# A change to a kernel

A Trainium2 kernel in Tile for eight cores. Each change is traced through the code before it is run; then its result is given, and at the end why.

## The inputs

From the reference program:

~~~python
D_MODEL = 2048
BATCH = 1
SEQ = 256
DEPTH = 1
A_HEADS = 8
A_HEAD_DIM = 128
A_WIDTH = A_HEADS * A_HEAD_DIM
MOBA_BLOCK = 256
MOBA_TOPK = 3
MOBA_Q_CHUNK = 16
ROPE_THETA = 500000.0
ROPE_DIM = A_HEAD_DIM // 4
R_HEADS = 8
R_KEY_DIM = 128
R_VAL_DIM = 128
R_KWIDTH = R_HEADS * R_KEY_DIM
R_VWIDTH = R_HEADS * R_VAL_DIM
R_CHUNK = 64
N_BRANCH = 2
D_FF = 4 * D_MODEL
D_IN = 3 * A_WIDTH + 2 * R_KWIDTH + 2 * R_VWIDTH + N_BRANCH * D_MODEL
EPS = 1e-6
kernel_name = "hybrid_moba_hgrn2_gated_merge_block"
_drawn_inputs = setup_float32
def setup_float32(seed: int = 0) -> dict:
    key = jax.random.key(0)
    ks = jax.random.split(key, 16)
    f32 = jnp.float32
    def nrm(k, shape, fan_in):
        return jax.random.normal(k, shape, f32) * (fan_in ** -0.5)
    def gain(k, shape):
        return 1.0 + 0.02 * jax.random.normal(k, shape, f32)
    return {
        "x": jax.random.normal(ks[0], (BATCH, SEQ, D_MODEL), f32),
        "w_in": nrm(ks[1], (DEPTH, D_MODEL, D_IN), D_MODEL),
        "b_gate": 0.02 * jax.random.normal(ks[2], (DEPTH, N_BRANCH, D_MODEL), f32),
        "attn_norm_g": gain(ks[3], (DEPTH, D_MODEL)),
        "q_norm_g": gain(ks[4], (DEPTH, A_HEAD_DIM)),
        "k_norm_g": gain(ks[5], (DEPTH, A_HEAD_DIM)),
        "hgrn_lb_logits": 0.5 * jax.random.normal(ks[6], (DEPTH + 1, R_KWIDTH), f32),
        "hgrn_out_norm_g": gain(ks[7], (DEPTH, R_VAL_DIM)),
        "w_up_a": nrm(ks[8], (DEPTH, A_WIDTH, D_MODEL), A_WIDTH),
        "w_up_r": nrm(ks[9], (DEPTH, R_VWIDTH, D_MODEL), R_VWIDTH),
        "w_out": nrm(ks[10], (DEPTH, D_MODEL, D_MODEL), D_MODEL),
        "mlp_norm_g": gain(ks[11], (DEPTH, D_MODEL)),
        "w_mlp1": nrm(ks[12], (DEPTH, D_MODEL, D_FF), D_MODEL),
        "w_mlp2": nrm(ks[13], (DEPTH, D_FF, D_MODEL), D_FF),
    }
def setup_float32(seed=0):
    import zlib
    import numpy as np
    out = dict(_drawn_inputs(seed))
    spreads = {}
    factors = {'b_gate': 8.0,
     'attn_norm_g': 7.369,
     'q_norm_g': 8.0,
     'k_norm_g': 8.0,
     'hgrn_lb_logits': 2.976,
     'hgrn_out_norm_g': 31.956,
     'mlp_norm_g': 9.127}
    for name, (base, spread) in spreads.items():
        noise = np.random.default_rng([zlib.crc32(name.encode()), seed]).standard_normal(out[name].shape)
        drawn = base * np.exp(spread * noise) if base else spread * noise
        out[name] = jnp.asarray(drawn.astype(out[name].dtype))
    for name, factor in factors.items():
        out[name] = (out[name] * factor).astype(out[name].dtype)
    return out
def setup_inputs():
    return {k: jnp.asarray(v).astype(jnp.bfloat16) for k, v in setup_float32(0).items()}
~~~

## The kernel

This version passes the check below.

~~~python
import numpy as np
import concourse.bass as bass
from concourse import mybir
from concourse.libnrt import PhysicalAddress, logical_to_physical_core_id
from concourse.replica_groups import get_dma_mask_from_physical
BF = mybir.dt.bfloat16
F32 = mybir.dt.float32
U8 = mybir.dt.uint8
ACT = mybir.ActivationFunctionType
ALU = mybir.AluOpType
AX = mybir.AxisListType
EPS = 1e-6
CORES = ("core_a", "core_b", "hbm")
def input_shard_spec():
    return {
        "w_up_a": (None, None, CORES),
        "w_up_r": (None, None, CORES),
        "w_out": (None, None, CORES),
        "w_mlp1": (None, None, CORES),
        "b_gate": (None, None, CORES),
        "mlp_norm_g": (None, CORES),
        "hgrn_lb_logits": (None, CORES),
    }
P2, P3, P4, P5, P6 = 31.8, 39.0, 45.4, 51.0, 67.8
LEVELS = ((23.0, 24.4, 25.0), (23.7, 25.0, 25.9), (25.1, 26.1, 26.6), (25.8, 26.7, 27.3),
          (26.7, 27.6, 28.3), (27.6, 28.2, 29.0), (28.4, 29.1, 29.9), (29.2, 29.8, 0))
LOADS_C = (18.6, 19.6)
LOADS_G = (22.4, 23.1, 24.6, 25.3)
LOADS_GATE = ((26.2, 27.6), (29.4, 31.0))
LOADS_UP = (34.2, 36.8)
LOADS_OUT = (38.8, 41.8)
LOADS_XO = 43.0
LOADS_W1 = ((43.8, 0, 0), (47.4, 0, 1), (51.4, 1, 0), (52.6, 1, 1), (54.0, 2, 0), (55.5, 2, 1), (57.0, 3, 0), (58.5, 3, 1))
LOADS_W2L = ((60.0, 0, 0), (61.5, 0, 1), (63.0, 1, 0), (64.5, 1, 1), (66.0, 2, 0), (67.5, 2, 1))
LOADS_W2G = ((69.2, 0), (70.8, 1))
def _tables():
    pos = np.arange(256, dtype=np.float32)
    inv = (500000.0 ** (-np.arange(0, 32, 2, dtype=np.float32) / 32)).astype(np.float32)
    ang = pos[:, None] * inv[None, :]
    cos = np.cos(ang).astype(np.float32).reshape(2, 128, 16)
    sin = np.sin(ang).astype(np.float32).reshape(2, 128, 16)
    rope = np.concatenate([cos, cos, -sin, sin], axis=2).transpose(1, 0, 2)
    s = np.arange(128)[:, None]
    t = np.arange(128)[None, :]
    masks = np.zeros((128, 8, 128), np.uint8)
    for l in range(7):
        c = 1 << l
        masks[:, l] = (s // (2 * c) == t // (2 * c)) & ((s // c) % 2 == 0) & ((t // c) % 2 == 1)
    masks[:, 7] = s == t
    return np.ascontiguousarray(rope), masks
def _after(tc, later, first):
    tc.add_manual_dep(
        later.ins, first.ins.name,
        mybir.DependencyInfo(mybir.DependencyClass.Sync, mybir.DependencyReason.DATA),
        reason="a load issued behind an exchange",
    )
def kernel(tc, ins, outs):
    nc = tc.nc
    out = outs[0]
    V, S, G, T = nc.vector, nc.scalar, nc.gpsimd, nc.tensor
    rope_np, masks_np = _tables()
    rope_d = nc.inline_tensor(rope_np)
    masks_d = nc.inline_tensor(masks_np)
    steps = []
    def at(place):
        def add(fn):
            steps.append((place, len(steps), fn))
            return fn
        return add
    last = {}
    def mm(*args, **kw):
        last["pe"] = T.matmul(*args, **kw)
    def paced(place, *loads):
        def run():
            for load in loads:
                _after(tc, load(), last["pe"])
        steps.append((place, len(steps), run))
    def mms(place, calls, each, size=4):
        for i in range(0, len(calls), size):
            def run(part=calls[i:i + size]):
                for args, kw in part:
                    mm(*args(), **kw)
            steps.append((place + i * each, len(steps), run))
    ET = mybir.EngineType
    with tc.manual_schedule(engines={ET.PE, ET.DVE, ET.Activation, ET.Pool, ET.SP}), \
         tc.sbuf_pool(name="cst", bufs=1) as cst, \
         tc.sbuf_pool(name="wts", bufs=1) as wts, \
         tc.sbuf_pool(name="act", bufs=1) as act, \
         tc.sbuf_pool(name="rot", bufs=2) as rot, \
         tc.psum_pool(name="pmm", bufs=4) as pmm, \
         tc.psum_pool(name="psm", bufs=4) as psm:
        def sb(name, shape, dt=BF, pool=None, **kw):
            return (pool or act).tile(shape, dt, name=name, **kw)
        def mm_bank(name, shape):
            return pmm.tile(shape, F32, name=name, tag="mm")
        def sm_bank(name, shape, dt=F32):
            return psm.tile(shape, dt, name=name, tag="sm")
        e1 = [sb(f"e1_{b}", [128, 256]) for b in range(2)]
        r1 = [sb(f"r1_{b}", [128, 8, 256]) for b in range(2)]
        e2 = [sb(f"e2_{h}", [128, 2, 128]) for h in range(2)]
        r2 = [sb(f"r2_{h}", [128, 8, 2, 128]) for h in range(2)]
        e3 = [sb(f"e3_{h}", [128, 2, 128]) for h in range(2)]
        r3 = [sb(f"r3_{h}", [128, 8, 2, 128]) for h in range(2)]
        eq = sb("eq", [128, 2], F32)
        rq = sb("rq", [128, 8, 2], F32)
        eu = sb("eu", [128, 2, 256])
        ru = sb("ru", [128, 8, 2, 256])
        r4 = [sb(f"r4_{h}", [128, 8, 256]) for h in range(2)]
        r5 = [sb(f"r5_{h}", [128, 8, 256]) for h in range(2)]
        rA = sb("rA", [128, 2, 256], F32)
        rB = sb("rB", [128, 2, 258], F32)
        rC = sb("rC", [128, 2, 2, 128])
        shared = [rA, rB, rC] + r1 + r2 + r3 + [rq, ru] + r4 + r5
        with tc.collective(replica_groups=[list(range(8))], shared_outs=[t[:] for t in shared], sems=len(shared)) as cc:
            sem_of = {id(t): cc.sems[i] for i, t in enumerate(shared)}
            def pair_swap(dst, src):
                for arm in tc.SwitchCoreId([mybir.EngineType.Pool], n=128):
                    even = arm.logical - arm.logical % 2
                    n = 0
                    for head in range(2):
                        to = PhysicalAddress.from_phys(logical_to_physical_core_id(even + head, arm.node_id_4), node_id=arm.node_id_4)
                        mask = get_dma_mask_from_physical(arm.pa.phys, to.phys)
                        n += mask.bit_count()
                        cc.remote_dma(dst[:, arm.logical % 2], src[:, head], remote_sem=sem_of[id(dst)],
                                      pid=to.pnc, routing_id=to.rid, dma_engine_mask=mask)
                cc.wait_inc(sem_of[id(dst)], n, acquire=[dst[:]])
            def gather(dst, src, pat="R p a t -> S p R a t"):
                n = cc.remote_dma_broadcast_einops(dst[:], src[:], remote_sem=sem_of[id(dst)], repeat=pat)
                cc.wait_inc(sem_of[id(dst)], n, acquire=[dst[:]])
            warm = sb("warm", [128, 256])
            V.memset(warm[:], 0.0)
            vec = sb("vec", [25, 128], pool=cst)
            vec2 = sb("vec2", [2, 128], pool=cst)
            nc.scalar.dma_start(out=vec[0:16, :], in_=ins["attn_norm_g"][0, :].rearrange("(k p) -> k p", p=128))
            x = [sb(f"xin{h}", [128, 2048], tag=f"xe{h}") for h in range(2)]
            for c in range(2):
                for h in range(2):
                    nc.sync.dma_start(out=x[h][:, c * 1024:(c + 1) * 1024], in_=ins["x"][0, h * 128:(h + 1) * 128, c * 1024:(c + 1) * 1024])
            pid = nc.sync.partition_id()
            ident = sb("ident", [128, 128], pool=cst)
            G.memset(ident[:], 1.0)
            G.affine_select(out=ident[:], in_=ident[:], compare_op=ALU.is_equal, fill=0.0, base=0, pattern=[[-1, 128]], channel_multiplier=1)
            nc.gpsimd.dma_start(out=vec[16:20, :], in_=ins["b_gate"][0].rearrange("b (k p) -> (b k) p", p=128))
            nc.gpsimd.dma_start(out=vec[20:22, :], in_=ins["hgrn_lb_logits"][:, :])
            nc.gpsimd.dma_start(out=vec[22:23, :], in_=ins["q_norm_g"][:, :])
            nc.gpsimd.dma_start(out=vec[23:24, :], in_=ins["k_norm_g"][:, :])
            nc.gpsimd.dma_start(out=vec[24:25, :], in_=ins["hgrn_out_norm_g"][:, :])
            nc.gpsimd.dma_start(out=vec2[:], in_=ins["mlp_norm_g"][0, :].rearrange("(k p) -> k p", p=128))
            masks = sb("masks", [128, 8, 128], U8, pool=cst)
            nc.gpsimd.dma_start(out=masks[:], in_=masks_d[:, :, :])
            rope = sb("rope", [128, 2, 64], F32, pool=cst)
            nc.gpsimd.dma_start(out=rope[:], in_=rope_d[:, :, :])
            identf = sb("identf", [128, 128], F32, pool=cst)
            G.tensor_copy(identf[:], ident[:])
            mhalf = sb("mhalf", [128, 4], F32, pool=cst)
            G.memset(mhalf[:], -0.5)
            ones_f = sb("ones_f", [128, 128], F32, pool=cst)
            G.memset(ones_f[:], 1.0)
            AT = sb("AT", [128, 2, 128])
            G.memset(AT[:], 0.0)
            causal = sb("causal", [128, 128], pool=cst)
            G.memset(causal[:], 0.0)
            G.affine_select(out=causal[:], in_=causal[:], compare_op=ALU.is_ge, fill=-1e30, base=0, pattern=[[-1, 128]], channel_multiplier=1)
            def rsqrt(dst, src, mult, n):
                G.tensor_scalar(dst, src, mult, EPS, ALU.mult, ALU.add)
                G.tensor_tensor(dst, dst, mhalf[:, 0:n], ALU.pow)
            win = ins["w_in"]
            par = pid % 2
            def load_in(dst, col, width, a=0, n=16):
                return nc.sync.dma_start(out=dst[:, a:a + n, :], in_=win[0, a * 128:(a + n) * 128, bass.ds(pid * width + col, width)].rearrange("(k p) c -> p k c", p=128))
            def load_pair(dst, even_col, odd_col, a):
                c = pid * 128 + even_col + par * (odd_col - 128 - even_col)
                return nc.sync.dma_start(out=dst[:, a * 8:a * 8 + 8, :], in_=win[0, a * 1024:(a + 1) * 1024, bass.ds(c, 256)].rearrange("(k p) c -> p k c", p=128))
            def load_k(dst, src, a, n=8):
                return nc.sync.dma_start(out=dst[:, a * n:a * n + n, :], in_=src[a * n * 128:(a + 1) * n * 128, :].rearrange("(k p) c -> p k c", p=128))
            wA = sb("wA", [128, 16, 256], pool=wts, tag="w8_0")
            wB = sb("wB", [128, 16, 256], pool=wts, tag="w8_1")
            wC = sb("wC", [128, 16, 256], pool=wts, tag="wig")
            wG = sb("wG", [128, 16, 128], pool=wts)
            wg = [sb(f"wg{b}", [128, 16, 256], pool=wts, tag=f"w8_{2 + b}") for b in range(2)]
            for a in range(2):
                load_pair(wA, 4096, 3072, a)
            for a in range(2):
                load_pair(wB, 0, 1024, a)
            xo = sb("xo", [128, 2, 256])
            wupt = sb("wupt", [128, 2, 8, 256], pool=wts, tag="wup")
            wo = sb("wo", [128, 16, 256], pool=wts)
            w1 = [sb(f"w1_{i}", [128, 16, 256], pool=wts) for i in range(2)]
            up_names = ("w_up_a", "w_up_r")
            def load_up(b):
                return nc.sync.dma_start(out=wupt[:, b], in_=ins[up_names[b]][0].rearrange("(k p) c -> p k c", p=128))
            def load_xo():
                return nc.sync.dma_start(out=xo[:], in_=ins["x"][0, :, bass.ds(pid * 256, 256)].rearrange("(h p) c -> p h c", p=128))
            def load_w1(i, a):
                return load_k(w1[i], ins["w_mlp1"][0, :, i * 256:(i + 1) * 256], a)
            for a in range(2):
                paced(LOADS_C[a], lambda a=a: load_pair(wC, 5120, 2048, a))
            for q in range(4):
                paced(LOADS_G[q], lambda q=q: load_in(wG, 6144, 128, q * 4, 4))
            for b in range(2):
                for a in range(2):
                    paced(LOADS_GATE[b][a], lambda b=b, a=a: load_in(wg[1 - b], (9216, 7168)[b], 256, a * 8, 8))
            for b in range(2):
                paced(LOADS_UP[b], lambda b=b: load_up(b))
                paced(LOADS_OUT[b], lambda b=b: load_k(wo, ins["w_out"][0], b))
            paced(LOADS_XO, load_xo)
            def _():
                pwm = mm_bank("pwm", [128, 256])
                for i in range(14):
                    T.matmul(pwm[:], warm[:, 0:128], warm[:], start=True, stop=True)
            at(9.1)(_)
            banks = {}
            col = sb("col", [128, 32], F32, pool=cst)
            @at(12.3)
            def _():
                pv = sm_bank("pv", [128, 16], BF)
                T.transpose(pv[:], vec[0:16, :], ident[0:16, 0:16])
                V.tensor_copy(col[:, 0:16], pv[:])
            hT = sb("hT", [128, 16, 256])
            ss = sb("ss", [128, 2, 2], F32)
            rs = sb("rs", [128, 2], F32)
            rsh = sb("rsh", [128, 2], F32)
            rs2 = sb("rs2", [128, 2], F32)
            junk = [sb(f"junk{i}", [128, 1032 if i == 1 else 1024], tag=f"j{i}")[:, 0:1024] for i in range(4)]
            hT_place = {(0, 0): 12.7, (0, 1): 13.4, (1, 0): 14.2, (1, 1): 15.0}
            def turn(c, h):
                m = 5 if c == 0 else 6
                k0 = c * 8
                pt = sm_bank("pt", [128, m, 128], BF)
                pu = pmm.tile([128, 8 - m, 128], BF, name="pt2", tag="mm")
                for k in range(8):
                    T.transpose(pt[:, k, :] if k < m else pu[:, k - m, :], x[h][:, (k0 + k) * 128:(k0 + k + 1) * 128], ident[:])
                V.tensor_tensor(hT[:, k0:k0 + m, h * 128:(h + 1) * 128], pt[:],
                                col[:, k0:k0 + m].unsqueeze(2).to_broadcast([128, m, 128]), ALU.mult)
                for k in range(m, 8):
                    S.activation(hT[:, k0 + k, h * 128:(h + 1) * 128], pu[:, k - m, :], ACT.Copy, scale=col[:, k0 + k:k0 + k + 1])
            for (c, h), p in hT_place.items():
                at(p)(lambda c=c, h=h: turn(c, h))
            @at(11.6)
            def _():
                for h in range(2):
                    S.activation(junk[h], x[h][:, 0:1024], ACT.Square, accum_out=ss[:, h, 0:1])
            dg = sb("dg", [128, 2, 128], F32, tag="tgt10")
            @at(16.5)
            def _():
                S.activation(junk[2], x[0][:, 1024:2048], ACT.Square, accum_out=ss[:, 0, 1:2])
                V.scalar_tensor_tensor(junk[3], x[1][:, 1024:2048], 1.0, x[1][:, 1024:2048], ALU.mult, ALU.mult, accum_out=ss[:, 1, 1:2])
                G.tensor_tensor(rs[:], ss[:, :, 0], ss[:, :, 1], ALU.add)
                rsqrt(rs[:], rs[:], 1.0 / 2048, 2)
            @at(19.0)
            def _():
                for h in range(2):
                    V.tensor_scalar(dg[:, h, :], identf[:], rs[:, h:h + 1], None, ALU.mult)
                G.tensor_scalar(rsh[:], rs[:], 0.5, 0.0, ALU.mult, ALU.add)
                G.tensor_tensor(rs2[:], rs[:], rs[:], ALU.mult)
                G.tensor_scalar(rs2[:], rs2[:], 1.0 / 128, 0.0, ALU.mult, ALU.add)
            RB = sb("RB", [128, 256], F32)
            @at(20.0)
            def _():
                prb = sm_bank("prb", [128, 2, 128])
                for h in range(2):
                    T.matmul(prb[:, h, :], ones_f[:], dg[:, h, :], start=True, stop=True)
                S.copy(RB[:], prb[:].rearrange("p h t -> p (h t)"))
            hb = sb("hb", [128, 4], F32, pool=cst)
            lb = sb("lb", [128, 4], F32, pool=cst)
            gains = sb("gains", [128, 3, 128], F32, pool=cst)
            @at(20.05)
            def _():
                pv2 = sm_bank("pv2", [128, 25], BF)
                T.transpose(pv2[:], vec[:], ident[0:25, 0:25])
                banks["pv2"] = pv2
            @at(21.5)
            def _():
                pg = sm_bank("pg", [128, 3, 128])
                for j in range(3):
                    T.matmul(pg[:, j, :], ident[0:25, 22 + j:23 + j].to_broadcast([25, 128]), vec[:], start=True, stop=True)
                banks["pg"] = pg
            @at(20.95)
            def _():
                V.tensor_copy(col[:, 16:25], banks["pv2"][:, 16:25])
                V.tensor_tensor(lb[:, 3:4], col[:, 20:21], col[:, 21:22], ALU.subtract)
                S.activation(lb[:, 3:4], lb[:, 3:4], ACT.Tanh, scale=0.5)
                V.tensor_scalar(hb[:], col[:, 16:20], 0.5, None, ALU.mult)
                V.tensor_scalar(lb[:, 0:1], lb[:, 3:4], 0.25, 0.75, ALU.mult, ALU.add)
                V.tensor_scalar(lb[:, 1:2], lb[:, 3:4], -0.25, 0.25, ALU.mult, ALU.add)
                V.tensor_scalar(lb[:, 2:3], lb[:, 3:4], 0.25, -0.25, ALU.mult, ALU.add)
            @at(25.9)
            def _():
                S.copy(gains[:, 0:2, :], banks["pg"][:, 0:2, :])
                S.activation(gains[:, 2, :], banks["pg"][:, 2, :], ACT.Copy, scale=0.25)
            mg = sb("mg", [128, 2], F32, pool=cst)
            @at(P2 + 1.0)
            def _():
                pv3 = sm_bank("pv3", [128, 2], BF)
                T.transpose(pv3[:], vec2[:], ident[0:2, 0:2])
                V.tensor_copy(mg[:], pv3[:])
            def proj_calls(w, c0, ps, t0=0, n=256, ks=range(16)):
                return [((lambda k=k: (ps(), w[:, k, c0:c0 + 128], hT[:, k, t0:t0 + n])), dict(start=(k == 0), stop=(k == 15))) for k in ks]
            def tok_calls(w, ps, h):
                return [((lambda k=k: (ps(), hT[:, k, h * 128:(h + 1) * 128], w[:, k, :])), dict(start=(k == 0), stop=(k == 15))) for k in range(16)]
            def open_bank(place, key, shape):
                at(place)(lambda: banks.__setitem__(key, mm_bank(key, shape)))
            def bank(key):
                return lambda: banks[key][:]
            sA = sb("sA", [128, 2, 256], F32, tag="j0")
            sB = sb("sB", [128, 2, 258], F32, tag="j1")
            sC = sb("sC", [128, 2, 2, 128], tag="j2")
            for a in range(2):
                open_bank(15.4, f"pA{a}", [128, 256])
                mms(15.5 + a * 1.05, proj_calls(wA, a * 128, bank(f"pA{a}"), ks=range(8)), 0.131)
                mms(17.6 + a * 1.05, proj_calls(wA, a * 128, bank(f"pA{a}"), ks=range(8, 16)), 0.131)
                @at(18.4 + a * 1.05)
                def _(a=a):
                    S.copy(sA[:, a, :], banks[f"pA{a}"][:])
            @at(19.6)
            def _():
                pair_swap(rA, sA)
            for h in range(2):
                open_bank(19.45 + h * 2.65, f"pB{h}", [128, 2, 128])
                mms(19.5 + h * 2.65, tok_calls(wB, bank(f"pB{h}"), h), 0.135)
                def evac(h=h):
                    pB = banks[f"pB{h}"]
                    dst = sB[:, :, h * 128:(h + 1) * 128]
                    if h == 0:
                        S.copy(dst, pB[:])
                    else:
                        V.tensor_copy(dst, pB[:])
                    for a in range(2):
                        jk = sb("jk", [128, 128], pool=rot)
                        S.activation(jk[:], pB[:, a, :], ACT.Square, accum_out=sB[:, a, 256 + h:257 + h])
                at((22.4, 24.45)[h])(evac)
            @at(24.6)
            def _():
                pair_swap(rB, sB)
            for h in range(2):
                open_bank(24.35 + h * 2.65, f"pC{h}", [128, 2, 128])
                mms(24.4 + h * 2.65, tok_calls(wC, bank(f"pC{h}"), h), 0.16)
                @at(26.9 + h * 2.75)
                def _(h=h):
                    S.activation(sC[:, :, h, :], banks[f"pC{h}"][:], ACT.Copy, scale=rs[:, h:h + 1])
            @at(29.7)
            def _():
                pair_swap(rC, sC)
            tg = sb("tg", [128, 2, 128], F32)
            gg = sb("gg", [128, 2, 128], F32)
            for h in range(2):
                open_bank(29.65 + h * 1.1, f"pG{h}", [128, 128])
                mms(29.7 + h * 1.1, tok_calls(wG, bank(f"pG{h}"), h), 0.07)
                @at(31.2 + h * 0.7)
                def _(h=h):
                    S.activation(tg[:, h, :], banks[f"pG{h}"][:], ACT.Tanh, scale=rsh[:, h:h + 1])
                    V.scalar_tensor_tensor(gg[:, h, :], tg[:, h, :], 1.0, gains[:, 2, :], ALU.add, ALU.mult)
            f = sb("f", [128, 256], F32)
            KS = sb("KS", [128, 256], F32)
            Q = sb("Q", [128, 256], F32)
            QP = sb("QP", [128, 256], F32)
            tq = sb("tq", [128, 256], F32, tag="tgt11")
            tf = sb("tf", [128, 256], F32, tag="tgt00")
            QKd = sb("QKd", [128, 2, 256])
            tots = sb("tots", [128, 256], F32, tag="tgt01")
            AT7 = sb("AT7", [128, 128])
            masks_v = masks[:]
            @at(21.4)
            def _():
                V.tensor_tensor(rA[:, 0, :], rA[:, 0, :], RB[:], ALU.mult)
                S.activation(tf[:], rA[:, 0, :], ACT.Tanh, scale=0.5)
                V.tensor_tensor(rA[:, 1, :], rA[:, 1, :], RB[:], ALU.mult)
                S.activation(tq[:], rA[:, 1, :], ACT.Tanh, scale=0.5)
                G.tensor_scalar(KS[:], tf[:], lb[:, 2:3], lb[:, 1:2], ALU.mult, ALU.add)
                V.tensor_scalar(f[:], tf[:], lb[:, 1:2], lb[:, 0:1], ALU.mult, ALU.add)
                V.scalar_tensor_tensor(Q[:], tq[:], 1.0, rA[:, 1, :], ALU.add, ALU.mult)
                V.tensor_tensor(QP[:], Q[:], f[:], ALU.mult)
                G.tensor_copy(QKd[:, 0, :], Q[:])
            @at(21.45)
            def _():
                G.tensor_scalar(QKd[:, 1, :], tf[:], lb[:, 2:3], lb[:, 1:2], ALU.mult, ALU.add)
            @at(25.0)
            def _():
                pd = sm_bank("pd", [128, 2, 128])
                for h in range(2):
                    T.matmul(pd[:, h, :], QKd[:, 1, h * 128:(h + 1) * 128], QKd[:, 0, h * 128:(h + 1) * 128], start=True, stop=True)
                banks["pd"] = pd
            at(25.8)(lambda: V.copy_predicated(AT[:], masks[:, 7:8, :].to_broadcast([128, 2, 128]), banks["pd"][:]))
            def tot(l):
                if l == 0:
                    return f[:].rearrange("p (b w) -> p b w", w=2)
                n = 256 >> l
                o = 256 - 2 * n
                return tots[:, o:o + n].rearrange("p (b w) -> p b w", w=2)
            def v4(t, c):
                return t[:].rearrange("p (b w c) -> p b w c", w=2, c=c)
            def level(l, place):
                c = 1 << l
                nb = 128 // c
                X = {}
                def copies():
                    X[0] = sb("X", [128, 256], pool=rot, tag="X", bufs=4)
                    S.copy(v4(X[0], c)[:, :, 0, :], v4(KS, c)[:, :, 0, :])
                    S.copy(v4(X[0], c)[:, :, 1, :], v4(QP, c)[:, :, 1, :])
                def grow():
                    t = tot(l)
                    V.tensor_tensor(v4(KS, c)[:, :, 0, :], v4(KS, c)[:, :, 0, :], t[:, :, 1:2].to_broadcast([128, nb, c]), ALU.mult)
                    V.tensor_tensor(v4(QP, c)[:, :, 1, :], v4(QP, c)[:, :, 1, :], t[:, :, 0:1].to_broadcast([128, nb, c]), ALU.mult)
                    if l < 6:
                        V.tensor_tensor(tot(l + 1).rearrange("p b w -> p (b w)"), t[:, :, 0], t[:, :, 1], ALU.mult)
                def product():
                    if l == 7:
                        p = sm_bank("pa7", [128, 128])
                        T.matmul(p[:], X[0][:, 0:128], X[0][:, 128:256], start=True, stop=True)
                        S.copy(AT7[:], p[:])
                        return
                    p = sm_bank("pa", [128, 2, 64])
                    for h in range(2):
                        T.matmul(p[:, h, :], X[0][:, h * 128:(h + 1) * 128],
                                 X[0][:, h * 128:(h + 1) * 128].rearrange("p (b w c) -> p b w c", w=2, c=c)[:, :, 1, :], start=True, stop=True)
                    X[1] = p
                def merge():
                    def hi(ap):
                        return ap.rearrange("p h (b w c) -> p h b w c", w=2, c=c)[:, :, :, 1, :]
                    nbh = nb // 2
                    V.copy_predicated(
                        hi(AT[:]), hi(masks[:, l:l + 1, :].to_broadcast([128, 2, 128])),
                        X[1][:].rearrange("p h (b c) -> p h b c", c=c))
                at(place[0])(copies)
                if l < 7:
                    at(place[0] + 0.1)(grow)
                    at(place[2])(merge)
                at(place[1])(product)
            for l, place in enumerate(LEVELS):
                level(l, place)
            scale = 128 ** -0.5
            qg = sb("qg", [128, 2, 2, 128], F32)
            rqk = sb("rqk", [128, 2, 2], F32)
            sqr = sb("sqr", [128, 2], F32)
            nsq = sb("nsq", [128, 2], F32)
            ra = sb("ra", [128, 2, 2, 32], F32)
            rb = sb("rb", [128, 2, 2, 32], F32)
            dgk = sb("dgk", [128, 2, 128], F32, tag="tgt10")
            qkT = sb("qkT", [128, 2, 256], F32)
            @at(26.6)
            def _():
                V.tensor_tensor(qg[:], rB[:, :, 0:256].rearrange("p j (h d) -> p j h d", h=2), gains[:, 0:2, :].unsqueeze(2).to_broadcast([128, 2, 2, 128]), ALU.mult)
            def tab(lo, n):
                return rope[:, :, lo:lo + n].unsqueeze(1).to_broadcast([128, 2, 2, n])
            @at(26.3)
            def _():
                G.tensor_tensor(rqk[:], rB[:, :, 256:258], rs2[:].unsqueeze(1).to_broadcast([128, 2, 2]), ALU.mult)
                rsqrt(rqk[:].rearrange("p j h -> p (j h)"), rqk[:].rearrange("p j h -> p (j h)"), 1.0, 4)
                G.tensor_tensor(rqk[:], rqk[:], rs[:].unsqueeze(1).to_broadcast([128, 2, 2]), ALU.mult)
                G.tensor_scalar(sqr[:], rqk[:, 0, :], scale, 0.0, ALU.mult, ALU.add)
            @at(27.1)
            def _():
                V.tensor_tensor(ra[:], qg[:, :, :, 0:32], tab(0, 32), ALU.mult)
                V.tensor_tensor(rb[:, :, :, 0:16], qg[:, :, :, 16:32], tab(32, 16), ALU.mult)
                V.tensor_tensor(rb[:, :, :, 16:32], qg[:, :, :, 0:16], tab(48, 16), ALU.mult)
                V.tensor_tensor(qg[:, :, :, 0:32], ra[:], rb[:], ALU.add)
            @at(28.4)
            def _():
                pq = sm_bank("pq", [128, 256])
                for h in range(2):
                    T.transpose(pq[:, h * 128:(h + 1) * 128], qg[:, 0, h, :], identf[:])
                V.tensor_copy(qkT[:, 0, :], pq[:])
                for h in range(2):
                    S.activation(dgk[:, h, :], identf[:], ACT.Copy, scale=rqk[:, 1, h:h + 1])
            @at(29.15)
            def _():
                pk = sm_bank("pk", [128, 256])
                for h in range(2):
                    T.matmul(pk[:, h * 128:(h + 1) * 128], qg[:, 1, h, :], dgk[:, h, :], start=True, stop=True)
                S.copy(qkT[:, 1, :], pk[:])
            mx = sb("mx", [128, 2], F32)
            ls = sb("ls", [128, 2], F32)
            pr = sb("pr", [128, 2, 256])
            for h in range(2):
                n = 128 * (h + 1)
                @at(30.0 + 0.35 * h)
                def _(h=h, n=n):
                    sc = sm_bank("sc", [128, 256])
                    banks[f"sc{h}"] = sc
                    T.matmul(sc[:, 0:n], qkT[:, 0, h * 128:(h + 1) * 128], qkT[:, 1, 0:n], start=True, stop=False, skip_group_check=True)
                    T.matmul(sc[:, n - 128:n], ident[:], causal[:], start=False, stop=True, skip_group_check=True)
                @at(30.3 + 0.5 * h)
                def _(h=h, n=n):
                    sc = banks[f"sc{h}"]
                    V.tensor_reduce(mx[:, h:h + 1], sc[:, 0:n], AX.X, ALU.max)
                    V.scalar_tensor_tensor(nsq[:, h:h + 1], mx[:, h:h + 1], -1.0, sqr[:, h:h + 1], ALU.mult, ALU.mult)
                    S.activation(pr[:, h, 0:n], sc[:, 0:n], ACT.Exp, bias=nsq[:, h:h + 1], scale=sqr[:, h:h + 1], accum_out=ls[:, h:h + 1])
                @at(31.1 + 0.2 * h)
                def _(h=h, n=n):
                    V.reciprocal(ls[:, h:h + 1], ls[:, h:h + 1])
                    V.tensor_scalar(pr[:, h, 0:n], pr[:, h, 0:n], ls[:, h:h + 1], None, ALU.mult)
            prT = sb("prT", [128, 3, 128], tag="prT")
            @at(32.2)
            def _():
                pp = sm_bank("pp", [128, 3, 128], BF)
                T.transpose(pp[:, 0, :], pr[:, 0, 0:128], ident[:])
                T.transpose(pp[:, 1, :], pr[:, 1, 0:128], ident[:])
                T.transpose(pp[:, 2, :], pr[:, 1, 128:256], ident[:])
                V.tensor_copy(prT[:], pp[:])
            @at(32.75)
            def _():
                po = sm_bank("po", [128, 2, 128])
                T.matmul(po[:, 0, :], rC[:, 1, 0, :], prT[:, 0, :], start=True, stop=True)
                T.matmul(po[:, 1, :], rC[:, 1, 0, :], prT[:, 1, :], start=True, stop=False)
                T.matmul(po[:, 1, :], rC[:, 1, 1, :], prT[:, 2, :], start=False, stop=True)
                S.copy(e1[0][:], po[:].rearrange("p h t -> p (h t)"))
            so = sb("so", [128, 2], F32)
            ro = sb("ro", [128, 2], F32)
            orn = sb("orn", [128, 2, 128], tag="orn")
            @at(31.6)
            def _():
                por = sm_bank("por", [128, 2, 128])
                banks["por"] = por
                T.matmul(por[:, 0, :], AT[:, 0, :], rC[:, 0, 0, :], start=True, stop=True)
                T.matmul(por[:, 1, :], AT[:, 1, :], rC[:, 0, 1, :], start=True, stop=False)
                T.matmul(por[:, 1, :], AT7[:], rC[:, 0, 0, :], start=False, stop=True)
                for h in range(2):
                    jk2 = sb("jk2", [128, 128], pool=rot)
                    S.activation(jk2[:], por[:, h, :], ACT.Square, scale=0.5, accum_out=so[:, h:h + 1])
                rsqrt(ro[:], so[:], 1.0 / 128, 2)
            @at(34.0)
            def _():
                for h in range(2):
                    V.scalar_tensor_tensor(orn[:, h, :], banks["por"][:, h, :], ro[:, h:h + 1], gg[:, h, :], ALU.mult, ALU.mult)
                pot = sm_bank("pot", [128, 2, 128], BF)
                for h in range(2):
                    T.transpose(pot[:, h, :], orn[:, h, :], ident[:])
                V.tensor_copy(e1[1][:], pot[:].rearrange("p h t -> p (h t)"))
                gather(r1[1], e1[1], "R p t -> S p R t")
            @at(33.0)
            def _():
                gather(r1[0], e1[0], "R p t -> S p R t")
            tgt = {}
            def gate(place, h, b):
                ts = slice(h * 128, (h + 1) * 128)
                key = f"pgt{h}{b}"
                open_bank(place - 0.01, key, [128, 2, 128])
                for j in range(2):
                    mms(place + 1.05 * j, proj_calls(wg[b], j * 128, (lambda j=j: banks[key][:, j, :]), h * 128, 128), 0.066)
                @at(place + 2.15)
                def _():
                    gs = sb("gs", [128, 2, 128], F32, pool=rot)
                    V.tensor_tensor(gs[:], banks[key][:], RB[:, ts].unsqueeze(1).to_broadcast([128, 2, 128]), ALU.mult)
                    t = tgt[h, b] = sb(f"tgt{h}{b}", [128, 2, 128], F32, tag=f"tgt{h}{b}")
                    for j in range(2):
                        S.activation(t[:, j, :], gs[:, j, :], ACT.Tanh, bias=hb[:, 2 * b + j:2 * b + j + 1], scale=0.5)
            gate(P2, 0, 1)
            gate(P2 + 2.1, 0, 0)
            gate(P2 + 4.2, 1, 1)
            gate(P3 + 2.0, 1, 0)
            def up_merge(place, h):
                ts = slice(h * 128, (h + 1) * 128)
                m = []
                def branch(b):
                    pu = mm_bank("pu", [128, 2, 128])
                    for j in range(2):
                        for k in range(8):
                            mm(pu[:, j, :], wupt[:, b, k, j * 128:(j + 1) * 128], r1[b][:, k, ts], start=(k == 0), stop=(k == 7))
                    mb = sb(f"mb{b}", [128, 2, 128], F32, pool=rot, tag=f"mb{b}")
                    V.scalar_tensor_tensor(mb[:], tgt[h, b][:], 1.0, pu[:], ALU.add, ALU.mult)
                    m.append(mb)
                def send():
                    V.tensor_tensor(e2[h][:], m[0][:], m[1][:], ALU.add)
                    gather(r2[h], e2[h])
                at(place)(lambda: branch(0))
                at(place + 1.05)(lambda: branch(1))
                at(place + 2.1)(send)
            up_merge(P3, 0)
            up_merge(P3 + 4.2, 1)
            xoT = sb("xoT", [128, 2, 256], F32, tag="j3")
            @at(P3 + 6.35)
            def _():
                pxo = sm_bank("pxo", [128, 2, 256], BF)
                for h in range(2):
                    for j in range(2):
                        T.transpose(pxo[:, j, h * 128:(h + 1) * 128], xo[:, h, j * 128:(j + 1) * 128], ident[:])
                S.copy(xoT[:], pxo[:])
            x1T = sb("x1T", [128, 2, 256], F32, tag="j0")
            def out_proj(place, h):
                ts = slice(h * 128, (h + 1) * 128)
                def run():
                    pw = mm_bank("pw", [128, 2, 128])
                    for j in range(2):
                        for k in range(16):
                            mm(pw[:, j, :], wo[:, k, j * 128:(j + 1) * 128], r2[h][:, k // 2, k % 2, :], start=(k == 0), stop=(k == 15))
                    V.scalar_tensor_tensor(x1T[:, :, ts], pw[:], 0.5, xoT[:, :, ts], ALU.mult, ALU.add)
                    V.tensor_tensor(e3[h][:], x1T[:, :, ts], mg[:].unsqueeze(2).to_broadcast([128, 2, 128]), ALU.mult)
                    gather(r3[h], e3[h])
                at(place)(run)
            out_proj(P4, 0)
            out_proj(P4 + 3.0, 1)
            w1 += [sb(f"w1_{i}", [128, 16, 256], pool=wts, tag=t) for i, t in ((2, "w8_1"), (3, "wig"))]
            w2l = [sb(f"w2l_{i}", [128, 2, 2048], pool=wts, tag=t) for i, t in enumerate(("w8_0", "w8_2", "w8_3"))]
            w2g = sb("w2g", [128, 8, 2, 256], pool=wts, tag="wup")
            def load_w2l(i, a):
                return nc.sync.dma_start(out=w2l[i][:, a, :], in_=ins["w_mlp2"][0, bass.ds(pid * 1024 + 256 + i * 256 + a * 128, 128), :])
            def load_w2g(a):
                return nc.sync.dma_start(
                    out=w2g[:, :, a, :],
                    in_=ins["w_mlp2"][0, :, bass.ds(pid * 256, 256)].rearrange("(r f p) c -> f p r c", f=8, p=128)[a])
            for p, i, a in LOADS_W1:
                paced(p, lambda i=i, a=a: load_w1(i, a))
            for p, i, a in LOADS_W2L:
                paced(p, lambda i=i, a=a: load_w2l(i, a))
            for p, a in LOADS_W2G:
                paced(p, lambda a=a: load_w2g(a))
            sx = sb("sx", [128, 2, 258], F32, tag="j1")
            r2s = sb("r2s", [128, 2], F32)
            x1 = sb("x1", [128, 2, 256], F32, tag="j2")
            @at(P5 + 4.0)
            def _():
                S.activation(sx[:, :, 0:256], x1T[:], ACT.Square)
            @at(P5 + 6.3)
            def _():
                pss = sm_bank("pss", [128, 2])
                for h in range(2):
                    for j in range(2):
                        T.matmul(pss[:, h:h + 1], sx[:, j, h * 128:(h + 1) * 128], ones_f[:, 0:1], start=(j == 0), stop=(j == 1))
                px1 = sm_bank("px1", [128, 2, 2, 128])
                for h in range(2):
                    for j in range(2):
                        T.transpose(px1[:, h, j, :], x1T[:, j, h * 128:(h + 1) * 128], identf[:])
                V.tensor_copy(eq[:], pss[:])
                S.copy(x1[:], px1[:].rearrange("p h j c -> p h (j c)"))
                gather(rq, eq, "R p a -> S p R a")
            @at(P6 + 5.0)
            def _():
                V.tensor_reduce(r2s[:], rq[:].rearrange("p r h -> p h r"), AX.X, ALU.add)
                V.tensor_scalar(r2s[:], r2s[:], 1.0 / 2048, EPS, ALU.mult, ALU.add)
                V.reciprocal(r2s[:], r2s[:])
            ul = sb("ul", [128, 6, 256])
            def up_mm(f, h, ps):
                for k in range(16):
                    mm(ps, w1[f // 2][:, k, (f % 2) * 128:(f % 2) * 128 + 128], r3[h][:, k // 2, k % 2, :], start=(k == 0), stop=(k == 15))
            def relu2(dst, ps, n):
                ur = sb(f"ur{n}", [128, n], F32, pool=rot)
                S.activation(ur[:], ps, ACT.Relu)
                V.tensor_tensor(dst, ur[:], ur[:], ALU.mult)
            def half_tile(f, h):
                ps = mm_bank("pmh", [128, 128])
                up_mm(f, h, ps[:])
                dst = eu[:, f, :] if f < 2 else ul[:, f - 2, :]
                relu2(dst[:, h * 128:(h + 1) * 128], ps[:], 128)
            def full_tile(f):
                pm = mm_bank("pm", [128, 2, 128])
                for h in range(2):
                    up_mm(f, h, pm[:, h, :])
                relu2(ul[:, f - 2, :], pm[:].rearrange("p h t -> p (h t)"), 256)
            for i, (f_, h) in enumerate(((0, 0), (1, 0), (0, 1), (1, 1))):
                at(P5 + 1.05 * i)(lambda f_=f_, h=h: half_tile(f_, h))
            at(P5 + 4.3)(lambda: gather(ru, eu))
            for f_ in range(2, 8):
                at(P5 + 2.1 * f_)(lambda f_=f_: full_tile(f_))
            e4 = [sb(f"e4_{h}", [128, 2048], tag=f"xe{h}") for h in range(2)]
            def down_local(h, n):
                pn = mm_bank("pn", [128, 512])
                for f in range(6):
                    mm(pn[:], ul[:, f, h * 128:(h + 1) * 128], w2l[f // 2][:, f % 2, n * 512:(n + 1) * 512], start=(f == 0), stop=(f == 5))
                if n % 2 == 0:
                    S.copy(e4[h][:, n * 512:(n + 1) * 512], pn[:])
                else:
                    V.tensor_copy(e4[h][:, n * 512:(n + 1) * 512], pn[:])
            def alltoall(h):
                inc = cc.remote_dma_broadcast_einops(r4[h][:], e4[h][:], remote_sem=sem_of[id(r4[h])], rearrange="R p (S c) -> S p R c")
                cc.wait_inc(sem_of[id(r4[h])], inc, acquire=[r4[h][:]])
            for h in range(2):
                for n in range(4):
                    at(P6 + 6.3 * h + 1.57 * n)(lambda h=h, n=n: down_local(h, n))
                at(P6 + 6.3 + 6.3 * h)(lambda h=h: alltoall(h))
            P7 = P6 + 12.6
            e5 = [sb(f"e5_{h}", [128, 256], tag=t) for h, t in enumerate(("prT", "orn"))]
            def down_shared(h):
                pz = mm_bank("pz", [128, 256])
                banks[f"pz{h}"] = pz
                for f in range(2):
                    for r in range(8):
                        mm(pz[:], ru[:, r, f, h * 128:(h + 1) * 128], w2g[:, r, f, :], start=(f == 0 and r == 0), stop=(h == 0 and f == 1 and r == 7))
                if h == 1:
                    for r in range(8):
                        mm(pz[:], ident[:], r4[h][:, r, :], start=False, stop=(r == 7))
            @at(P7 - 1.5)
            def _():
                red = sb("red", [128, 256], F32, pool=rot, tag="mb0")
                V.tensor_reduce(red[:], r4[0][:].rearrange("p r c -> p c r"), AX.X, ALU.add)
                V.scalar_tensor_tensor(x1[:, 0, :], red[:], r2s[:, 0:1], x1[:, 0, :], ALU.mult, ALU.add)
            def finish(h):
                V.scalar_tensor_tensor(e5[h][:], banks[f"pz{h}"][:], r2s[:, h:h + 1], x1[:, h, :], ALU.mult, ALU.add)
                gather(r5[h], e5[h], "R p f -> S p R f")
            def store(h):
                nc.sync.dma_start(out=out[0, h * 128:(h + 1) * 128, :], in_=r5[h][:].rearrange("p r c -> p (r c)"))
            for h in range(2):
                at(P7 + 2.1 * h)(lambda h=h: down_shared(h))
                at(P7 + 2.1 + 3.1 * h)(lambda h=h: finish(h))
                at(P7 + 6.5 + h)(lambda h=h: store(h))
            for _, _, fn in sorted(steps, key=lambda s: s[:2]):
                fn()
~~~

## The check

Each version is built for the chip and then run in the instruction-level simulator with its race detector on. The run must end, and the outputs must be finite and agree with the reference within bounds. A version can fail by a data race, a semaphore race, a deadlock, NaN or inf, wrong values, a read of memory that it has not written, or a refusal by the build. The simulator fills memory that was never written with NaN and refuses most reads of bytes that still belong to an earlier tile. Tile gives a tile its slot at its first write; tiles of one tag take their slots in the order in which the code first writes them, while other ready work may be reordered; a deadlock over slots is found when the kernel is built.

## Change 1, to the kernel above

~~~diff
--- before.py
+++ after.py
@@ -22,9 +22,12 @@
         "hgrn_lb_logits": (None, CORES),
     }
 P2, P3, P4, P5, P6 = 31.8, 39.0, 45.4, 51.0, 67.8
-LEVELS = ((23.0, 24.4, 25.0), (23.7, 25.0, 25.9), (25.1, 26.1, 26.6), (25.8, 26.7, 27.3),
-          (26.7, 27.6, 28.3), (27.6, 28.2, 29.0), (28.4, 29.1, 29.9), (29.2, 29.8, 0))
-LOADS_C = (18.6, 19.6)
+LEVELS = ((23.1, 23.4, 23.75, 24.05, 24.75, 25.05), (23.85, 24.1, 24.5, 24.75, 25.2, 25.55),
+          (24.6, 24.95, 25.2, 25.45, 25.9, 26.3), (25.3, 25.6, 25.9, 26.15, 26.55, 26.9),
+          (26.1, 26.4, 26.6, 26.85, 27.3, 27.65), (26.75, 27.05, 27.25, 27.5, 27.95, 28.3),
+          (27.4, 27.7, 28.0, 28.35, 28.7, 29.0), (28.1, 0, 28.7, 0, 29.4, 0))
+ON_POOL = (0, 1, 2, 3, 4)
+LOADS_C = (19.3, 20.0)
 LOADS_G = (22.4, 23.1, 24.6, 25.3)
 LOADS_GATE = ((26.2, 27.6), (29.4, 31.0))
 LOADS_UP = (34.2, 36.8)
@@ -162,8 +165,8 @@
             G.memset(causal[:], 0.0)
             G.affine_select(out=causal[:], in_=causal[:], compare_op=ALU.is_ge, fill=-1e30, base=0, pattern=[[-1, 128]], channel_multiplier=1)
             def rsqrt(dst, src, mult, n):
-                G.tensor_scalar(dst, src, mult, EPS, ALU.mult, ALU.add)
-                G.tensor_tensor(dst, dst, mhalf[:, 0:n], ALU.pow)
+                G.tensor_scalar(dst, src, mult, 0.0, ALU.mult, ALU.add)
+                G.tensor_scalar(dst, dst, EPS, -0.5, ALU.add, ALU.pow)
             win = ins["w_in"]
             par = pid % 2
             def load_in(dst, col, width, a=0, n=16):
@@ -264,18 +267,18 @@
             hb = sb("hb", [128, 4], F32, pool=cst)
             lb = sb("lb", [128, 4], F32, pool=cst)
             gains = sb("gains", [128, 3, 128], F32, pool=cst)
-            @at(20.05)
+            @at(19.45)
             def _():
                 pv2 = sm_bank("pv2", [128, 25], BF)
                 T.transpose(pv2[:], vec[:], ident[0:25, 0:25])
                 banks["pv2"] = pv2
-            @at(21.5)
+            @at(20.06)
             def _():
                 pg = sm_bank("pg", [128, 3, 128])
                 for j in range(3):
                     T.matmul(pg[:, j, :], ident[0:25, 22 + j:23 + j].to_broadcast([25, 128]), vec[:], start=True, stop=True)
                 banks["pg"] = pg
-            @at(20.95)
+            @at(19.9)
             def _():
                 V.tensor_copy(col[:, 16:25], banks["pv2"][:, 16:25])
                 V.tensor_tensor(lb[:, 3:4], col[:, 20:21], col[:, 21:22], ALU.subtract)
@@ -284,7 +287,7 @@
                 V.tensor_scalar(lb[:, 0:1], lb[:, 3:4], 0.25, 0.75, ALU.mult, ALU.add)
                 V.tensor_scalar(lb[:, 1:2], lb[:, 3:4], -0.25, 0.25, ALU.mult, ALU.add)
                 V.tensor_scalar(lb[:, 2:3], lb[:, 3:4], 0.25, -0.25, ALU.mult, ALU.add)
-            @at(25.9)
+            @at(20.95)
             def _():
                 S.copy(gains[:, 0:2, :], banks["pg"][:, 0:2, :])
                 S.activation(gains[:, 2, :], banks["pg"][:, 2, :], ACT.Copy, scale=0.25)
@@ -324,12 +327,13 @@
                     if h == 0:
                         S.copy(dst, pB[:])
                     else:
-                        V.tensor_copy(dst, pB[:])
+                        for a in range(2):
+                            V.tensor_copy(dst[:, a, :], pB[:, a, :])
                     for a in range(2):
                         jk = sb("jk", [128, 128], pool=rot)
                         S.activation(jk[:], pB[:, a, :], ACT.Square, accum_out=sB[:, a, 256 + h:257 + h])
-                at((22.4, 24.45)[h])(evac)
-            @at(24.6)
+                at((22.7, 24.65)[h])(evac)
+            @at(25.3)
             def _():
                 pair_swap(rB, sB)
             for h in range(2):
@@ -371,7 +375,7 @@
                 V.scalar_tensor_tensor(Q[:], tq[:], 1.0, rA[:, 1, :], ALU.add, ALU.mult)
                 V.tensor_tensor(QP[:], Q[:], f[:], ALU.mult)
                 G.tensor_copy(QKd[:, 0, :], Q[:])
-            @at(21.45)
+            @at(22.9)
             def _():
                 G.tensor_scalar(QKd[:, 1, :], tf[:], lb[:, 2:3], lb[:, 1:2], ALU.mult, ALU.add)
             @at(25.0)
@@ -389,21 +393,17 @@
                 return tots[:, o:o + n].rearrange("p (b w) -> p b w", w=2)
             def v4(t, c):
                 return t[:].rearrange("p (b w c) -> p b w c", w=2, c=c)
-            def level(l, place):
+            def level(l, cK, gK, cQ, gQ, prod, merge):
                 c = 1 << l
                 nb = 128 // c
                 X = {}
-                def copies():
+                @at(cK)
+                def _():
                     X[0] = sb("X", [128, 256], pool=rot, tag="X", bufs=4)
                     S.copy(v4(X[0], c)[:, :, 0, :], v4(KS, c)[:, :, 0, :])
-                    S.copy(v4(X[0], c)[:, :, 1, :], v4(QP, c)[:, :, 1, :])
-                def grow():
-                    t = tot(l)
-                    V.tensor_tensor(v4(KS, c)[:, :, 0, :], v4(KS, c)[:, :, 0, :], t[:, :, 1:2].to_broadcast([128, nb, c]), ALU.mult)
-                    V.tensor_tensor(v4(QP, c)[:, :, 1, :], v4(QP, c)[:, :, 1, :], t[:, :, 0:1].to_broadcast([128, nb, c]), ALU.mult)
-                    if l < 6:
-                        V.tensor_tensor(tot(l + 1).rearrange("p b w -> p (b w)"), t[:, :, 0], t[:, :, 1], ALU.mult)
-                def product():
+                at(cQ)(lambda: S.copy(v4(X[0], c)[:, :, 1, :], v4(QP, c)[:, :, 1, :]))
+                @at(prod)
+                def _():
                     if l == 7:
                         p = sm_bank("pa7", [128, 128])
                         T.matmul(p[:], X[0][:, 0:128], X[0][:, 128:256], start=True, stop=True)
@@ -414,20 +414,25 @@
                         T.matmul(p[:, h, :], X[0][:, h * 128:(h + 1) * 128],
                                  X[0][:, h * 128:(h + 1) * 128].rearrange("p (b w c) -> p b w c", w=2, c=c)[:, :, 1, :], start=True, stop=True)
                     X[1] = p
-                def merge():
-                    def hi(ap):
-                        return ap.rearrange("p h (b w c) -> p h b w c", w=2, c=c)[:, :, :, 1, :]
-                    nbh = nb // 2
-                    V.copy_predicated(
-                        hi(AT[:]), hi(masks[:, l:l + 1, :].to_broadcast([128, 2, 128])),
-                        X[1][:].rearrange("p h (b c) -> p h b c", c=c))
-                at(place[0])(copies)
-                if l < 7:
-                    at(place[0] + 0.1)(grow)
-                    at(place[2])(merge)
-                at(place[1])(product)
+                if l == 7:
+                    return
+                @at(gK)
+                def _():
+                    t = tot(l)
+                    V.tensor_tensor(v4(KS, c)[:, :, 0, :], v4(KS, c)[:, :, 0, :], t[:, :, 1:2].to_broadcast([128, nb, c]), ALU.mult)
+                    if l < 6:
+                        V.tensor_tensor(tot(l + 1).rearrange("p b w -> p (b w)"), t[:, :, 0], t[:, :, 1], ALU.mult)
+                @at(gQ)
+                def _():
+                    E = G if l in ON_POOL else V
+                    E.tensor_tensor(v4(QP, c)[:, :, 1, :], v4(QP, c)[:, :, 1, :], tot(l)[:, :, 0:1].to_broadcast([128, nb, c]), ALU.mult)
+                def hi(ap):
+                    return ap.rearrange("p h (b w c) -> p h b w c", w=2, c=c)[:, :, :, 1, :]
+                at(merge)(lambda: V.copy_predicated(
+                    hi(AT[:]), hi(masks[:, l:l + 1, :].to_broadcast([128, 2, 128])),
+                    X[1][:].rearrange("p h (b c) -> p h b c", c=c)))
             for l, place in enumerate(LEVELS):
-                level(l, place)
+                level(l, *place)
             scale = 128 ** -0.5
             qg = sb("qg", [128, 2, 2, 128], F32)
             rqk = sb("rqk", [128, 2, 2], F32)
@@ -442,12 +447,14 @@
                 V.tensor_tensor(qg[:], rB[:, :, 0:256].rearrange("p j (h d) -> p j h d", h=2), gains[:, 0:2, :].unsqueeze(2).to_broadcast([128, 2, 2, 128]), ALU.mult)
             def tab(lo, n):
                 return rope[:, :, lo:lo + n].unsqueeze(1).to_broadcast([128, 2, 2, n])
-            @at(26.3)
-            def _():
-                G.tensor_tensor(rqk[:], rB[:, :, 256:258], rs2[:].unsqueeze(1).to_broadcast([128, 2, 2]), ALU.mult)
-                rsqrt(rqk[:].rearrange("p j h -> p (j h)"), rqk[:].rearrange("p j h -> p (j h)"), 1.0, 4)
-                G.tensor_tensor(rqk[:], rqk[:], rs[:].unsqueeze(1).to_broadcast([128, 2, 2]), ALU.mult)
-                G.tensor_scalar(sqr[:], rqk[:, 0, :], scale, 0.0, ALU.mult, ALU.add)
+            for j_ in (1, 0):
+                @at(26.95 + 1.5 * (1 - j_))
+                def _(j=j_):
+                    G.tensor_tensor(rqk[:, j, :], rB[:, j, 256:258], rs2[:], ALU.mult)
+                    G.tensor_scalar(rqk[:, j, :], rqk[:, j, :], EPS, -0.5, ALU.add, ALU.pow)
+                    if j == 0:
+                        G.tensor_tensor(rqk[:, j, :], rqk[:, j, :], rs[:], ALU.mult)
+                        G.tensor_scalar(sqr[:], rqk[:, 0, :], scale, 0.0, ALU.mult, ALU.add)
             @at(27.1)
             def _():
                 V.tensor_tensor(ra[:], qg[:, :, :, 0:32], tab(0, 32), ALU.mult)
@@ -460,8 +467,10 @@
                 for h in range(2):
                     T.transpose(pq[:, h * 128:(h + 1) * 128], qg[:, 0, h, :], identf[:])
                 V.tensor_copy(qkT[:, 0, :], pq[:])
-                for h in range(2):
-                    S.activation(dgk[:, h, :], identf[:], ACT.Copy, scale=rqk[:, 1, h:h + 1])
+            @at(28.2)
+            def _():
+                for h in range(2):
+                    V.tensor_scalar(dgk[:, h, :], identf[:], rqk[:, 1, h:h + 1], rs[:, h:h + 1], ALU.mult, ALU.mult)
             @at(29.15)
             def _():
                 pk = sm_bank("pk", [128, 256])
~~~

### Trace

1. Hunks in order.
 - LEVELS becomes six places per level, with `ON_POOL` added; LOADS_C moves to 19.3 and 20.0.
 - `rsqrt` drops `mhalf` and uses two Pool `tensor_scalar` calls, the second `(EPS, -0.5, add, pow)`.
 - `pv2` moves to 19.45, `pg` to 20.06, the `col`/`lb`/`hb` step to 19.9, `gains` to 20.95 (tag "sm").
 - The evacuation of pB1 splits into two copies; evacuations move to 22.7 and 24.65, and the rB swap to 25.3.
 - `QKd[:, 1]` moves to 22.9.
 - `level` is split into cK, gK, cQ, gQ, prod and merge (X, KS, QP, tots, AT).
 - `rqk` is computed per j, with k first; `dgk` moves to VectorE at 28.2 and takes `rs` as a second scalar.

2. `sorted(steps, key=lambda s: s[:2])` fixes the emission order, so the places are the program. Each moved step has to come after its writers.
 - `pv2` at 19.45 reads `vec`, loaded before any step.
 - The 19.9 step reads `banks["pv2"]`, set at 19.45, and writes `lb` and `hb`. The readers of `lb` are at 21.4 and 22.9, and those of `hb` lie past P2.
 - `pg` at 20.06 precedes `gains` at 20.95; `gains` is read from 26.6 on. Each name is set before its use.

3. Does the "sm" tag (4 slots) still rotate?
 - First writes run pv, pt four times, pv2 (19.45), prb (20.0), pg (20.06), pa0 (24.75), pd (25.0), pa1 (25.2), pa2 (25.9), pa3 (26.55), pa4 (27.3), pa5 (27.95), pq (28.4), pa6 (28.7), pk (29.15), pa7 (29.4), sc0 (30.0).
 - pv2 is last read at 19.9, prb in its own step, pg at 20.95. pa0 is read at 25.05, pd at 25.8, pa1 at 25.55.
 - The tile four after pa0 is pa3, at 26.55. Four after pd is pa4, at 27.3. Four after pa3 (read 26.9) is pa6 at 28.7. Four after pa5 (read 28.3) is pa7.
 - At most two are live, around 25.2 (pa0 has gone by then, leaving pd and pa1). No first write precedes the release it needs.

4. The "mm" tag. pB0 opens at 19.45 and is read at 22.7; pB1 opens at 22.1 and is read at 24.65.
 - Then pC0 (24.35) and pC1 (27.0) follow in the slots of pA0 and pA1, read at 18.4 and 19.45. pG0, at 29.65, is four after pB0, free since 22.7.
 - The last pB1 matmul group sits at 22.15 + 12 × 0.135 = 23.77, before 24.65, and `pair_swap(rB, sB)` at 25.3 follows both evacuations. The later places cost no slot.

5. The split copy: `dst[:, a, :]` on `sB[:, :, 128:256]` gives [128, 128], and `pB[:, a, :]` the same, so both halves are covered. ScalarE's Square reads the same bank. The Trainium skill's PSUM page makes two engines reading one bank and quadrant a collision; Tile serializes same-bank pairs of two engines within a tensor, and these are one tile, so the accesses are ordered.

6. Level recurrence on KS. cK(l) has to follow gK(l-1) and precede gK(l).
 - l=0: cK 23.1, gK 23.4. l=1: 23.85, 24.1. l=2: 24.6, 24.95. l=3: 25.3, 25.6. l=4: 26.1, 26.4. l=5: 26.75, 27.05. l=6: 27.4, 27.7. l=7: cK 28.1.
 - Every number rises in that chain. KS is first written at 21.4.

7. Recurrence on QP. cQ, gQ: 23.75, 24.05; 24.5, 24.75; 25.2, 25.45; 25.9, 26.15; 26.6, 26.85; 27.25, 27.5; 28.0, 28.35; then cQ7 28.7. It rises as well.
 - Levels 0 to 4 run gQ on Pool, 5 and 6 on VectorE. A cross-engine chain S read, G write, S read on QP is tracked as ordinary dependencies, and Tile makes the semaphores.
 - The Pool operands QP, f and tots are all SBUF F32. For l=0 the shape is [128, 128, 1] on all sides; for l=4, nb = 8 and c = 16, [128, 8, 16]. Each element's partition belongs to one Q7 core, so the skill's warning about Pool instructions reading another core's partitions does not bite.

8. Could gQ read a tot overwritten or not yet written? `tot(l+1)` is written in gK(l). gQ(1) at 24.75 reads columns 0 to 127 of tots, written at 23.4. gQ(4) at 26.85 reads offset 256 - 32 = 224, width 16, written by gK(3) at 25.6. gQ(6) at 28.35 reads offset 248, width 4, written at 27.05. The ranges do not overlap, and `if l < 6` stops at tot(6). f is not rewritten. Closed.

9. X has `bufs=4`. X4 at 26.1 needs prod0 (24.75), X5 at 26.75 needs prod1 (25.2), X6 at 27.4 needs prod2 (25.9), X7 at 28.1 needs prod3 (26.55). Each prod follows both copies: prod0 24.75 after cQ0 23.75, prod6 28.7 after cQ6 28.0, prod7 29.4 after cQ7 28.7. X is fully written before PE reads it.

10. Is the zero in level 7 a misplaced step? `if l == 7: return` comes before `at(gK)`, and cQ7 is 28.7, so the zeros for gK, gQ and merge are never used. Closures `c`, `l` and `X` belong to one `level` call; `merge` is only a number.

11. AT: merges 25.05 to 29.0 and the diagonal at 25.8 use disjoint masks, so moving merge 1 ahead of the diagonal alters nothing. `por` reads AT at 31.6 and AT7 (29.4) then too. `QKd[:, 1]` at 22.9 recomputes from tf, not from the grown KS, and pd reads it at 25.0. tf's tag tgt00 is next taken past P2.

12. Values of `rsqrt`: src·mult + 0, then (x + EPS)^-0.5, the same formula; arguments are non-negative. Is a Pool `tensor_scalar` with pow legal? The printed kernel already uses `ALU.pow` on Pool in `tensor_tensor` and two-op immediates in `tensor_scalar`; the Trainium skill does not say whether this pair is allowed. No printed line refuses it, so it stays a small residual. `mhalf` is now written and unread, which harms nothing.

13. The rqk split. For j=1 at 26.95: rB[:, 1, 256:258]·rs2, + EPS, pow. For j=0 at 28.45, the same and then ·rs and `sqr`. `_(j=j_)` binds each value.
 - The k side lost its ·rs, and `dgk` restores it: `identf · rqk[:, 1, h] · rs[:, h]`. Both pointer scalars are F32, meeting the skill's rule that two share a dtype.
 - dgk at 28.2 follows 26.95, and pk at 29.15 follows dgk. `sqr` at 28.45 precedes its use at 30.3. The rB reads follow the swap's `acquire` at 25.3.
 - dgk's tag tgt10 was dg's, last read at 20.0.

14. Loads C at 19.3 and 20.0 hang on `last["pe"]`, set from 15.5 on; wC has its own slot so far, and its first reader is at 24.4. Swaps stay in the order A, B, C on every core, with each send ahead of its wait, so peers cannot block each other.

15. Weighing: every chain checked rises in emission order, slots are freed before reuse, and the formulas match. The riskiest new access is Pool's in-place update of QP between two ScalarE copies, closed by cQ(l+1) lying after gQ(l) at every level. The remaining doubt is the Pool add/pow pair. The forecast is a pass.

Verdict before the run: it passes the check (chance of passing: 90 in 100).

### Result

The version was refused by the build.

~~~text
AssertionError: tensor_scalar on nc.gpsimd: op0=add and op1=pow must each be one of bypass, add, subtract, mult, max, min, is_equal, is_gt, is_ge, is_le, is_lt, the Pool engine's TENSOR_SCALAR op set (neuron-cc: NCC_IXCG966 "Instruction engine check failed (Pool)"; a bit-vector op pair is a Vector-engine-only form there, NCC_IBIR766). not_equal and the bit-vector ops run on nc.vector.tensor_scalar; divide, pow, mod and abs_max on neither engine's tensor_scalar
~~~

## Trying a fix

The build refuses a Pool `tensor_scalar` with op0=add and op1=pow: the listed set contains add but not pow. Step 12 left exactly this pair open. Change 1 wrote it twice: as the second line of `rsqrt`, first emitted by the step at 16.5, and in the per-j `rqk` step at 26.95 and 28.45. The message names no line; by emission order the 16.5 call is likely the one refused, and the other would fail next. VectorE offers no way out, since its `tensor_scalar` has no pow either. A repair has to raise to -0.5 through Pool's `tensor_tensor` with `mhalf`, the form that the kernel before the change built and passed with, and add EPS in a mult/add `tensor_scalar` before it. The split by j and the moved `rs` stay.

~~~diff
--- before.py
+++ after.py
@@ -166,6 +166,6 @@
             G.affine_select(out=causal[:], in_=causal[:], compare_op=ALU.is_ge, fill=-1e30, base=0, pattern=[[-1, 128]], channel_multiplier=1)
             def rsqrt(dst, src, mult, n):
-                G.tensor_scalar(dst, src, mult, 0.0, ALU.mult, ALU.add)
-                G.tensor_scalar(dst, dst, EPS, -0.5, ALU.add, ALU.pow)
+                G.tensor_scalar(dst, src, mult, EPS, ALU.mult, ALU.add)
+                G.tensor_tensor(dst, dst, mhalf[:, 0:n], ALU.pow)
             win = ins["w_in"]
             par = pid % 2
@@ -452,5 +452,6 @@
                 def _(j=j_):
                     G.tensor_tensor(rqk[:, j, :], rB[:, j, 256:258], rs2[:], ALU.mult)
-                    G.tensor_scalar(rqk[:, j, :], rqk[:, j, :], EPS, -0.5, ALU.add, ALU.pow)
+                    G.tensor_scalar(rqk[:, j, :], rqk[:, j, :], 1.0, EPS, ALU.mult, ALU.add)
+                    G.tensor_tensor(rqk[:, j, :], rqk[:, j, :], mhalf[:, 0:2], ALU.pow)
                     if j == 0:
                         G.tensor_tensor(rqk[:, j, :], rqk[:, j, :], rs[:], ALU.mult)
~~~

Both pow calls become the `tensor_tensor` form that already passed. `mhalf` is [128, 4] F32 and written before any step, so the slices of 2 columns match `rqk[:, j, :]` and `rs`, and no new tile is needed. The formulas are unchanged. The risk lies in what the refusal hid: the split levels with Pool's share of QP, and the moved places. Their recurrences and slots rise in emission order, so a pass is likely. Chance of passing: 88 in 100.

The patched version passed the check.

The message's op set rules out both add/pow calls, and the run shows that the rest of change 1 passes with them replaced; no run tested either hunk alone, and the patched version was not run on a chip. The try's "has to raise to -0.5 through Pool's `tensor_tensor`" and "VectorE offers no way out" are too strong: the Trainium skill's page "ScalarE: Activation LUTs" gives another route to a reciprocal square root, VectorE's reciprocal followed by a `Sqrt` ACTIVATE, which was not run here. The patch cures the fault for the check. It gives up the `rsqrt` rewrite, which returns to its earlier two lines, and the single-call add/pow in `rqk`, now two Pool calls per j.

## Why change 1 failed

The deciding rule is the message's: an op of a Pool `tensor_scalar` has to be in that instruction's own op set, whatever other instruction forms accept. Before the change, `G.tensor_tensor(dst, dst, mhalf[:, 0:n], ALU.pow)` kept these lines inside the rule, since the exponent came as a tensor filled by `G.memset(mhalf[:], -0.5)`, and `tensor_scalar` carried only mult and add.

On a chip. The build refuses this version, so no program exists and nothing reaches a chip.

The trace in hindsight. Step 12 went wrong. It asked whether a Pool `tensor_scalar` with pow is legal and joined two separate precedents, `ALU.pow` in `tensor_tensor` and two-op immediates in `tensor_scalar`. Neither shows `pow` as a `tensor_scalar` op. It then let "No printed line refuses it" shrink the doubt to "a small residual".

The printed code gave a hint: the passing `rsqrt` already used a two-op `tensor_scalar` for mult and add, yet took the exponent -0.5 from a constant tile, `mhalf`, through `tensor_tensor`, where an immediate would have needed no tile. Every `pow` in that kernel goes through it. Step 12 noted that `mhalf` was now unread and drew nothing from it. The patched version reads it again in both places.

Step 13 checked dtypes and order for `rqk` without asking about the same op pair again.

To carry over. When a change moves an ALU op such as `pow` from `tensor_tensor` to an immediate of `tensor_scalar` on Pool, check that op against the op set of that instruction on that engine; its use in another instruction form is no evidence. A constant tile that the change leaves unread is a prompt to ask why it was there.
